# FFN down-projection: both token tiles accumulated together with half-height, row-tiled matmuls

A Trainium2 kernel in Tile, reviewed for correctness before it was run.

## The reference

~~~python
import math
import jax, jax.numpy as jnp
from jax import lax
import numpy as np
D_MODEL = 1024
BATCH = 1
SEQ = 256
DEPTH = 2
D_MIX = D_MODEL
SSD_INNER = D_MIX // 2
SSD_HEAD_DIM = 64
SSD_HEADS = SSD_INNER // SSD_HEAD_DIM
SSD_GROUPS = 2
SSD_STATE = 128
SSD_CONV = 4
SSD_CHUNK = 128
SSD_XBC = SSD_INNER + 2 * SSD_GROUPS * SSD_STATE
POOL_WIDTH = D_MIX // 4
POOL_GROUPS = 4
POOL_GROUP_DIM = POOL_WIDTH // POOL_GROUPS
ATTN_WIDTH = D_MIX - SSD_INNER - POOL_WIDTH
ATTN_HEAD_DIM = 64
ATTN_HEADS = ATTN_WIDTH // ATTN_HEAD_DIM
ROPE_DIM = ATTN_HEAD_DIM // 4
ROPE_THETA = 500000.0
MOBA_BLOCK = 256
MOBA_TOPK = 3
MOBA_QCHUNK = 64
D_FF = 2816
RMS_EPS = 1e-6
OFF_Z = 0
OFF_XBC = OFF_Z + SSD_INNER
OFF_DT = OFF_XBC + SSD_XBC
OFF_POOL = OFF_DT + SSD_HEADS
OFF_Q = OFF_POOL + POOL_WIDTH
OFF_K = OFF_Q + ATTN_WIDTH
OFF_V = OFF_K + ATTN_WIDTH
IN_COLS = OFF_V + ATTN_WIDTH
kernel_name = "hymba_ssd_pool_moba_macaron"
def _rmsnorm(x, g):
    x32 = x.astype(jnp.float32)
    y = x32 * lax.rsqrt(jnp.mean(x32 * x32, axis=-1, keepdims=True) + RMS_EPS)
    return y.astype(x.dtype) * g
def _swiglu(h, wg, wu, wd):
    return (jax.nn.silu(h @ wg) * (h @ wu)) @ wd
def _partial_rope(t, pos):
    half = ROPE_DIM // 2
    inv_freq = ROPE_THETA ** (-jnp.arange(0, ROPE_DIM, 2, dtype=jnp.float32) / ROPE_DIM)
    ang = pos[:, None] * inv_freq[None, :]
    cos = jnp.cos(ang)[None, :, None, :]
    sin = jnp.sin(ang)[None, :, None, :]
    t32 = t[..., :ROPE_DIM].astype(jnp.float32)
    x1, x2 = t32[..., :half], t32[..., half:]
    rot = jnp.concatenate([x1 * cos - x2 * sin, x2 * cos + x1 * sin], axis=-1).astype(t.dtype)
    return jnp.concatenate([rot, t[..., ROPE_DIM:]], axis=-1)
def _ssd_chunked(xdt, dA, Bm, Cm):
    b, S, H, P = xdt.shape
    G = SSD_GROUPS
    HG = H // G
    N = Bm.shape[-1]
    L = SSD_CHUNK
    nc = S // L
    x = xdt.reshape(b, nc, L, G, HG, P)
    a = dA.reshape(b, nc, L, G, HG).transpose(0, 3, 4, 1, 2)
    Bc = Bm.reshape(b, nc, L, G, N)
    Cc = Cm.reshape(b, nc, L, G, N)
    a_cs = jnp.cumsum(a, axis=-1)
    causal = jnp.tril(jnp.ones((L, L), dtype=bool))
    seg = jnp.exp(jnp.where(causal, a_cs[..., :, None] - a_cs[..., None, :], -jnp.inf))
    cb = jnp.einsum('bclgn,bcsgn->bgcls', Cc, Bc)
    y_diag = jnp.einsum('bgcls,bghcls,bcsghp->bclghp', cb, seg, x)
    decay_in = jnp.exp(a_cs[..., -1:] - a_cs)
    states = jnp.einsum('bclgn,bghcl,bclghp->bcghpn', Bc, decay_in, x)
    chunk_decay = jnp.exp(a_cs[..., -1])
    def step(h, inp):
        st, dec = inp
        return h * dec[..., None, None] + st, h
    h0 = jnp.zeros(states.shape[:1] + states.shape[2:], states.dtype)
    _, prev = lax.scan(step, h0, (jnp.moveaxis(states, 1, 0), jnp.moveaxis(chunk_decay, -1, 0)))
    prev = jnp.moveaxis(prev, 0, 1)
    y_off = jnp.einsum('bclgn,bcghpn,bghcl->bclghp', Cc, prev, jnp.exp(a_cs))
    return (y_diag + y_off).reshape(b, S, H, P)
def _ssd_mixer(z, xbc, dt_raw, conv_w, conv_b, dt_bias, a_log, d_skip, norm_g):
    b, S, C = xbc.shape
    xbc = lax.conv_general_dilated(
        xbc, conv_w[:, None, :], window_strides=(1,), padding=[(SSD_CONV - 1, 0)],
        dimension_numbers=('NWC', 'WIO', 'NWC'), feature_group_count=C)
    xbc = jax.nn.silu(xbc + conv_b)
    gn = SSD_GROUPS * SSD_STATE
    xs = xbc[..., :SSD_INNER].reshape(b, S, SSD_HEADS, SSD_HEAD_DIM)
    Bm = xbc[..., SSD_INNER:SSD_INNER + gn].reshape(b, S, SSD_GROUPS, SSD_STATE)
    Cm = xbc[..., SSD_INNER + gn:].reshape(b, S, SSD_GROUPS, SSD_STATE)
    dt = jax.nn.softplus((dt_raw + dt_bias).astype(jnp.float32))
    A = -jnp.exp(a_log.astype(jnp.float32))
    y = _ssd_chunked(xs * dt[..., None], dt * A, Bm, Cm)
    y = y + d_skip[:, None] * xs
    y = y.reshape(b, S, SSD_INNER).astype(z.dtype)
    return _rmsnorm(y * jax.nn.silu(z), norm_g)
def _pool_mixer(u, pool_w, pool_scale):
    S = u.shape[1]
    c = jnp.cumsum(u.astype(jnp.float32), axis=1)
    t = jnp.arange(1, S + 1, dtype=jnp.float32)
    outs = []
    for g in range(POOL_GROUPS):
        w = 2 ** (g + 1)
        sl = slice(g * POOL_GROUP_DIM, (g + 1) * POOL_GROUP_DIM)
        cg = c[..., sl]
        shifted = jnp.pad(cg, ((0, 0), (w, 0), (0, 0)))[:, :S]
        mean = (cg - shifted) / jnp.minimum(t, float(w))[None, :, None]
        outs.append(jnp.einsum('bsc,cd->bsd', (mean - u[..., sl]).astype(u.dtype), pool_w[g]))
    return jnp.concatenate(outs, axis=-1) * pool_scale
def _moba_attention(q, k, v):
    b, S, H, Dh = q.shape
    q = q.transpose(0, 2, 1, 3)
    k = k.transpose(0, 2, 1, 3)
    v = v.transpose(0, 2, 1, 3)
    nb = -(-S // MOBA_BLOCK)
    sp = nb * MOBA_BLOCK
    topk = min(MOBA_TOPK, nb)
    pad = ((0, 0), (0, 0), (0, sp - S), (0, 0))
    k_pad = jnp.pad(k, pad)
    v_pad = jnp.pad(v, pad)
    kb = k_pad.reshape(b, H, nb, MOBA_BLOCK, Dh)
    vb = v_pad.reshape(b, H, nb, MOBA_BLOCK, Dh)
    k_mean = jnp.mean(kb.astype(jnp.float32), axis=3)
    gate = jnp.einsum('bhsd,bhnd->bhsn', q.astype(jnp.float32), k_mean)
    q_blk = jnp.arange(S) // MOBA_BLOCK
    past = jnp.arange(nb)[None, :] < q_blk[:, None]
    gate = jnp.where(past, gate, -jnp.inf)
    _, sel = lax.top_k(gate, topk)
    sel_valid = sel < q_blk[None, None, :, None]
    nq = S // MOBA_QCHUNK
    def chunks(t):
        return jnp.moveaxis(t.reshape((b, H, nq, MOBA_QCHUNK) + t.shape[3:]), 2, 0)
    bidx = jnp.arange(b)[:, None, None, None]
    hidx = jnp.arange(H)[None, :, None, None]
    scale = Dh ** -0.5
    def attend(args):
        qi, si, vi, ci = args
        start = ci * MOBA_QCHUNK
        q_pos = start + jnp.arange(MOBA_QCHUNK)
        kg = kb[bidx, hidx, si]
        vg = vb[bidx, hidx, si]
        s_sel = jnp.einsum('bhqd,bhqkjd->bhqkj', qi, kg).astype(jnp.float32) * scale
        s_sel = jnp.where(vi[..., None], s_sel, -jnp.inf).reshape(b, H, MOBA_QCHUNK, topk * MOBA_BLOCK)
        own = (start // MOBA_BLOCK) * MOBA_BLOCK
        ko = lax.dynamic_slice_in_dim(k_pad, own, MOBA_BLOCK, axis=2)
        vo = lax.dynamic_slice_in_dim(v_pad, own, MOBA_BLOCK, axis=2)
        s_own = jnp.einsum('bhqd,bhjd->bhqj', qi, ko).astype(jnp.float32) * scale
        k_pos = own + jnp.arange(MOBA_BLOCK)
        s_own = jnp.where(k_pos[None, :] <= q_pos[:, None], s_own, -jnp.inf)
        p = jax.nn.softmax(jnp.concatenate([s_sel, s_own], axis=-1), axis=-1).astype(v.dtype)
        p_sel = p[..., :topk * MOBA_BLOCK].reshape(b, H, MOBA_QCHUNK, topk, MOBA_BLOCK)
        return (jnp.einsum('bhqkj,bhqkjd->bhqd', p_sel, vg)
                + jnp.einsum('bhqj,bhjd->bhqd', p[..., topk * MOBA_BLOCK:], vo))
    out = lax.map(attend, (chunks(q), chunks(sel), chunks(sel_valid), jnp.arange(nq)))
    out = jnp.moveaxis(out, 0, 2).reshape(b, H, S, Dh)
    return out.transpose(0, 2, 1, 3).reshape(b, S, H * Dh)
def _hybrid_mixer(h, w_in, conv_w, conv_b, dt_bias, a_log, d_skip, ssd_norm, pool_w, pool_scale, w_out):
    b, S, _ = h.shape
    proj = h @ w_in
    z = proj[..., OFF_Z:OFF_XBC]
    xbc = proj[..., OFF_XBC:OFF_DT]
    dt_raw = proj[..., OFF_DT:OFF_POOL]
    u = proj[..., OFF_POOL:OFF_Q]
    pos = jnp.arange(S, dtype=jnp.float32)
    q = _partial_rope(proj[..., OFF_Q:OFF_K].reshape(b, S, ATTN_HEADS, ATTN_HEAD_DIM), pos)
    k = _partial_rope(proj[..., OFF_K:OFF_V].reshape(b, S, ATTN_HEADS, ATTN_HEAD_DIM), pos)
    v = proj[..., OFF_V:IN_COLS].reshape(b, S, ATTN_HEADS, ATTN_HEAD_DIM)
    y_ssd = _ssd_mixer(z, xbc, dt_raw, conv_w, conv_b, dt_bias, a_log, d_skip, ssd_norm)
    y_pool = _pool_mixer(u, pool_w, pool_scale).astype(h.dtype)
    y_attn = _moba_attention(q, k, v)
    return jnp.concatenate([y_ssd, y_pool, y_attn], axis=-1) @ w_out
def setup_inputs(seed: int = 0) -> dict:
    key = jax.random.key(seed)
    ks = jax.random.split(key, 24)
    f32 = jnp.float32
    def nrm(k, shape, fan_in):
        return jax.random.normal(k, shape, f32) * fan_in ** -0.5
    def gain(k, shape):
        return 1.0 + 0.05 * jax.random.normal(k, shape, f32)
    u_dt = jax.random.uniform(ks[9], (DEPTH, SSD_HEADS), f32)
    dt0 = jnp.exp(u_dt * (math.log(0.1) - math.log(0.001)) + math.log(0.001))
    dt_bias = dt0 + jnp.log(-jnp.expm1(-dt0))
    a_log = jnp.log(jax.random.uniform(ks[10], (DEPTH, SSD_HEADS), f32, 1.0, 16.0))
    return {
        "x": jax.random.normal(ks[0], (BATCH, SEQ, D_MODEL), f32),
        "ff1_norm_pre": gain(ks[1], (DEPTH, D_MODEL)),
        "ff1_w_gate": nrm(ks[2], (DEPTH, D_MODEL, D_FF), D_MODEL),
        "ff1_w_up": nrm(ks[3], (DEPTH, D_MODEL, D_FF), D_MODEL),
        "ff1_w_down": nrm(ks[4], (DEPTH, D_FF, D_MODEL), D_FF),
        "ff1_norm_post": gain(ks[5], (DEPTH, D_MODEL)),
        "mix_norm_pre": gain(ks[6], (DEPTH, D_MODEL)),
        "w_in": nrm(ks[7], (DEPTH, D_MODEL, IN_COLS), D_MODEL),
        "conv_w": nrm(ks[8], (DEPTH, SSD_CONV, SSD_XBC), SSD_CONV),
        "conv_b": 0.01 * jax.random.normal(ks[11], (DEPTH, SSD_XBC), f32),
        "dt_bias": dt_bias,
        "a_log": a_log,
        "d_skip": gain(ks[12], (DEPTH, SSD_HEADS)),
        "ssd_norm": gain(ks[13], (DEPTH, SSD_INNER)),
        "pool_w": nrm(ks[14], (DEPTH, POOL_GROUPS, POOL_GROUP_DIM, POOL_GROUP_DIM), POOL_GROUP_DIM),
        "pool_scale": gain(ks[15], (DEPTH, POOL_WIDTH)),
        "w_out": nrm(ks[16], (DEPTH, D_MIX, D_MODEL), D_MIX),
        "mix_norm_post": gain(ks[17], (DEPTH, D_MODEL)),
        "ff2_norm_pre": gain(ks[18], (DEPTH, D_MODEL)),
        "ff2_w_gate": nrm(ks[19], (DEPTH, D_MODEL, D_FF), D_MODEL),
        "ff2_w_up": nrm(ks[20], (DEPTH, D_MODEL, D_FF), D_MODEL),
        "ff2_w_down": nrm(ks[21], (DEPTH, D_FF, D_MODEL), D_FF),
        "ff2_norm_post": gain(ks[22], (DEPTH, D_MODEL)),
    }
def reference(x, ff1_norm_pre, ff1_w_gate, ff1_w_up, ff1_w_down, ff1_norm_post,
              mix_norm_pre, w_in, conv_w, conv_b, dt_bias, a_log, d_skip, ssd_norm,
              pool_w, pool_scale, w_out, mix_norm_post,
              ff2_norm_pre, ff2_w_gate, ff2_w_up, ff2_w_down, ff2_norm_post):
    h = x
    for l in range(DEPTH):
        f = _swiglu(_rmsnorm(h, ff1_norm_pre[l]), ff1_w_gate[l], ff1_w_up[l], ff1_w_down[l])
        h = h + 0.5 * _rmsnorm(f, ff1_norm_post[l])
        m = _hybrid_mixer(_rmsnorm(h, mix_norm_pre[l]), w_in[l], conv_w[l], conv_b[l], dt_bias[l],
                          a_log[l], d_skip[l], ssd_norm[l], pool_w[l], pool_scale[l], w_out[l])
        h = h + _rmsnorm(m, mix_norm_post[l])
        f = _swiglu(_rmsnorm(h, ff2_norm_pre[l]), ff2_w_gate[l], ff2_w_up[l], ff2_w_down[l])
        h = h + 0.5 * _rmsnorm(f, ff2_norm_post[l])
    return h
_drawn_inputs = setup_inputs
def setup_inputs(seed=0):
    import zlib
    import numpy as np
    out = dict(_drawn_inputs(seed))
    spreads = {}
    factors = {'conv_b': 4.859}
    for name, (base, spread) in spreads.items():
        noise = np.random.default_rng([zlib.crc32(name.encode()), seed]).standard_normal(out[name].shape)
        drawn = base * np.exp(spread * noise) if base else spread * noise
        out[name] = __import__('jax').numpy.asarray(drawn.astype(out[name].dtype))
    for name, factor in factors.items():
        out[name] = (out[name] * factor).astype(out[name].dtype)
    return out
~~~

## The kernel before

This version passed the check below.

Parts that the change does not touch are left out, as marked.

~~~python
import math
from contextlib import ExitStack
import numpy as np
import concourse.bass as bass
import concourse.tile as tile
from concourse import mybir
from concourse._compat import with_exitstack
F32 = mybir.dt.float32
F32R = mybir.dt.float32r
BF16 = mybir.dt.bfloat16
AF = mybir.ActivationFunctionType
ALU = mybir.AluOpType
AX = mybir.AxisListType
P = 128
D = 1024
S = 256
NT = S // P
DEPTH = 2
KD = D // P
FF = 2816
NU = FF // 256
HEADS = 8
EPS = 1e-6
UNIT = 2048
QDT = 264
RAW_BUFS = 4
SPLIT_BUFS = 5
TAIL = 4
FIRST, QUADS, PAIRS = (0, 1), (2, 5, 8), (4, 7, 10)
C_ID, C_U, C_SGT, C_NEG, C_CNT, C_CS = 0, 128, 256, 384, 512, 1024
C_ALL = C_CS + 2 * 32
V_CW, V_CB, V_PS, V_PW = 0, 32, 40, 42
V_ALL = V_PW + 256
R_DTB, R_AL, R_DS, R_SN = 0, 8, 16, 24
R_ALL = R_SN + 512
class Weights:
    def __init__(self, nc, rawp, splitp):
        self.nc, self.rawp, self.splitp = nc, rawp, splitp
        self.units, self.raw, self.jobs, self.parts = [], {}, [], {}
        self.loaded = self.live = self.split = self.held = 0
    def unit(self, src, cols=UNIT):
        self.units.append((src, cols))
        return len(self.units) - 1
    def job(self, unit, sum_of=None, free=(), pieces=2, add=None):
        self.jobs.append((unit, sum_of, free, pieces, add))
        return len(self.jobs) - 1
    def plan(self, src, cols=UNIT, pieces=2):
        u = self.unit(src, cols)
        return self.job(u, free=(u,), pieces=pieces)
    def load(self, pieces=1):
        i = self.loaded
        src, cols = self.units[i]
        t = self.rawp.tile([P, KD * QDT], F32, tag="raw", name=f"raw{i}")
# ... lines 54 to 62 left out
    def split_next(self, only=None):
# ... lines 64 to 66 left out
        if i not in self.parts:
            self.parts[i] = [self.splitp.tile([P, KD * QDT], F32R, tag=x, name=f"{x}{i}") for x in ("hi", "lo")]
        hi, lo = self.parts[i]
        step = cols // pieces
        for c in range(0, cols, step):
            if only and c // step not in only:
                continue
            s = slice(c, c + step)
            if sum_of:
                x, op, y = sum_of
                nc.vector.tensor_tensor(raw[:, s], self.raw[x][:, s], self.raw[y][:, s], op=op)
                if add and c + step == cols:
                    nc.gpsimd.dma_start(self.raw[add[0]][:, :cols], add[1], accum_op=ALU.add)
            nc.scalar.activation(hi[:, s], raw[:, s], AF.Copy)
            nc.vector.tensor_tensor(lo[:, s], raw[:, s], hi[:, s].bitcast(F32), op=ALU.subtract)
        if only and pieces - 1 not in only:
            return
        for v in free:
# ... lines 85 to 87 left out
        self.held += 1
    def pump(self):
        while True:
            if self.loaded < len(self.units) and self.live < RAW_BUFS:
                self.load()
            elif self.split < len(self.jobs) and self.held < SPLIT_BUFS and self.ready():
                self.split_next()
            else:
                return
    def get(self, i):
        while i >= self.split:
            assert self.held < SPLIT_BUFS, (i, self.held)
# ... lines 100 to 103 left out
        return self.parts[i]
    def done(self, i):
        del self.parts[i]
        self.held -= 1
@with_exitstack
def hybrid_trunk_kernel(ctx: ExitStack, tc: tile.TileContext, a, out: bass.AP):
    nc = tc.nc
    consts = ctx.enter_context(tc.tile_pool(name="consts", bufs=1))
    rawp = ctx.enter_context(tc.tile_pool(name="rawp", bufs=RAW_BUFS))
    splitp = ctx.enter_context(tc.tile_pool(name="splitp", bufs=SPLIT_BUFS))
    tmp = ctx.enter_context(tc.tile_pool(name="tmp", bufs=1))
    small = ctx.enter_context(tc.tile_pool(name="small", bufs=6))
    psum = ctx.enter_context(tc.tile_pool(name="psum", bufs=4, space=bass.MemoryType.PSUM))
    ids = iter(range(10**6))
    def buf(dtype=F32, n=512, tag="t"):
        return tmp.tile([P, n], dtype, tag=tag, name=f"{tag}{next(ids)}", bufs={"t": 22, "n": 8}[tag])
    def tiny(n):
        return small.tile([P, n], F32, tag=f"s{n}", name=f"s{next(ids)}", bufs=2 if n > 64 else 12)
    def bank(tag="wk"):
        return psum.tile([P, 512], F32, tag=tag, name=f"{tag}{next(ids)}")
    def banks2():
        return [bank("acc"), bank("acc")]
    W = Weights(nc, rawp, splitp)
    h = consts.tile([P, NT, D], F32, name="h")
# ... lines 128 to 132 left out
    cst = consts.tile([P, C_ALL], F32, name="cst")
    ident = consts.tile([P, P], F32, name="ident")
# ... lines 135 to 139 left out
    halfexp = consts.tile([P, 1], F32, name="halfexp")
    nc.gpsimd.memset(halfexp, -0.5)
    after_r = consts.tile([P, P], F32R, name="after_r")
    ident_b, neg_b = (consts.tile([P, P], BF16, name=f"b{i}") for i in range(2))
# ... lines 144 to 149 left out
    for _ in range(6):
        nc.tensor.matmul(warm, zeros[:, :P], zeros, start=True, stop=True)
    def more_constants():
        nc.sync.dma_start(cst, a["consts"])
# ... lines 154 to 156 left out
    gains = consts.tile([P, 2, D], F32, name="gains")
    xT = [consts.tile([P, KD, S], F32R, name=f"xT{i}") for i in range(2)]
# ... lines 159 to 161 left out
    def split_into(dst, at, src_f32):
        hi, lo = dst[0][at], dst[1][at]
        split_into.last = nc.scalar.activation(hi, src_f32, AF.Copy)
        nc.vector.tensor_tensor(lo, src_f32, hi.bitcast(F32), op=ALU.subtract)
    def rsqrt_sum(ssq, eps):
        v, r = tiny(1), tiny(1)
        nc.vector.tensor_scalar(v, ssq[0], eps, None, op0=ALU.add)
        for s in ssq[1:]:
            w = tiny(1)
            nc.scalar.activation(w, s, AF.Identity, bias=v)
            v = w
        nc.gpsimd.tensor_tensor(r, v, halfexp, op=ALU.pow)
        return r
    def square_sum(x, n, gain=1.0):
        junk, ssq = buf(BF16, 512, "n"), tiny(1)
        nc.scalar.activation(junk, x, AF.Square, scale=1.0 / (gain * math.sqrt(n)), accum_out=ssq)
        return ssq
    def post(t, f, gain, store=None):
        fg = [buf(tag="n"), buf(tag="n")]
        def scaled(i):
            nc.vector.tensor_tensor(fg[i], f[i], gains[:, 1, i * 512 : (i + 1) * 512], op=ALU.mult)
        ssq = [square_sum(f[0], D, gain)]
        scaled(0)
        ssq.append(square_sum(f[1], D, gain))
        r = rsqrt_sum(ssq, EPS / (gain * gain))
        scaled(1)
        for i in range(2):
            s = slice(i * 512, (i + 1) * 512)
            nc.vector.scalar_tensor_tensor(h[:, t, s], fg[i], r, h[:, t, s], op0=ALU.mult, op1=ALU.add)
            if store:
                store(t, s)
    def pre_scale(t, gain=None):
        r = rsqrt_sum([square_sum(h[:, t, i * 512 : (i + 1) * 512], D) for i in range(2)], EPS)
        xn = [buf(tag="n"), buf(tag="n")]
        for i in range(2):
            s = slice(i * 512, (i + 1) * 512)
            nc.vector.scalar_tensor_tensor(xn[i], h[:, t, s], r, gain[i] if gain else gains[:, 0, s], op0=ALU.mult, op1=ALU.mult)
        return xn
    def pre_turn(t, xn, left=None, late=False):
        turned = []
        for i in range(2):
            ps = bank()
            for k in range(4):
                nc.tensor.transpose(ps[:, k * P : (k + 1) * P], xn[i][:, k * P : (k + 1) * P], ident)
            at = (slice(None), slice(4 * i, 4 * i + 4), slice(t * P, (t + 1) * P))
            split_into(xT, at, ps.rearrange("p (k n) -> p k n", k=4))
            turned.append(ps)
        def keep():
            for i in range(2):
                left[i] = buf()
                nc.scalar.activation(left[i], turned[i], AF.Copy)
        if left is None:
            return
        if t == 0:
            return keep if late else keep()
        def part(name, x):
            left[name] = (buf(F32R, tag="n"), buf(F32R, tag="n"))
            split_into(left[name], (slice(None), slice(None)), x)
            left[name] = [y.rearrange("p (k n) -> p k n", k=4) for y in left[name]]
        s1, s3 = buf(), buf()
        x11, x12 = left.pop(0), left.pop(1)
        nc.scalar.activation(s1, turned[1], AF.Copy)
        nc.vector.tensor_tensor(s1, turned[0], s1, op=ALU.subtract)
        part("S1", s1)
        nc.vector.tensor_tensor(s3, x11, turned[0], op=ALU.subtract)
        nc.vector.tensor_tensor(x11, s1, x11, op=ALU.subtract)
        part("S2", x11)
        part("S3", s3)
        nc.vector.tensor_tensor(x12, x12, x11, op=ALU.add)
        part("S4", x12)
        for i, (name, k, t_) in enumerate((("X11", 0, 0), ("X12", 4, 0), ("X22", 4, 1))):
            left[name] = [x[:, k : k + 4, t_ * P : (t_ + 1) * P] for x in xT]
    def mm_feat(ps, u, c, x=xT, ncols=256):
        hi, lo = (w[:, : KD * ncols].rearrange("p (k n) -> p k n", k=KD) for w in W.get(u))
        s = slice(c, c + P)
        for i, (w, y) in enumerate(((hi, x[0]), (hi, x[1]), (lo, x[0]))):
            for k in range(KD):
                nc.tensor.matmul(ps, w[:, k, s], y[:, k, :], start=i == 0 and k == 0, stop=i == 2 and k == KD - 1)
    def mm_tok(ps, u, t, ncols=256):
        hi, lo = (w[:, : KD * ncols].rearrange("p (k n) -> p k n", k=KD) for w in W.get(u))
        s = slice(t * P, (t + 1) * P)
        for i, (x, w) in enumerate(((xT[0], hi), (xT[0], lo), (xT[1], hi))):
            for k in range(KD):
                nc.tensor.matmul(ps, x[:, k, s], w[:, k, :], start=i == 0 and k == 0, stop=i == 2 and k == KD - 1)
    def mm_half(ps, us, t, pin=False):
        for h, u in enumerate(us):
            hi, lo = (w[:, :UNIT].rearrange("p (k n) -> p k n", k=4) for w in W.get(u))
            x = [y[:, 4 * h : 4 * h + 4, t * P : (t + 1) * P] for y in xT]
            parts = [(k, i) for i in range(3) for k in range(4)]
            for n, (k, i) in enumerate(parts):
                y, w = ((x[0], hi), (x[0], lo), (x[1], hi))[i]
                m = nc.tensor.matmul(ps, y[:, k, :], w[:, k, :], start=h == 0 and n == 0,
                                     stop=h == 1 and n == len(parts) - 1)
                if pin:
                    tc.keep_in_program_order(m)
            if t == NT - 1:
                W.done(u)
    def mm_rows(acc, u, t, xs, first, last):
        hi, lo = (w[:, :UNIT].rearrange("p (j n) -> p j n", j=2) for w in W.get(u))
        s = slice(t * P, (t + 1) * P)
        xh, xl = (x.rearrange("p (j n) -> p j n", j=2) for x in xs)
        parts = [(j, i, b) for i in range(3) for j in range(2) for b in range(2)]
        if last:
            parts.sort(key=lambda p: p[2])
        for j, i, b in parts:
            x, w = ((xh, hi), (xh, lo), (xl, hi))[i]
            nc.tensor.matmul(acc[b], x[:, j, s], w[:, j, b * 512 : (b + 1) * 512],
                             start=first and j == 0 and i == 0, stop=last and j == 1 and i == 2)
    def plan_ffn(l, n):
        p = {}
        def down(i):
            p["d", i] = W.plan(a[f"ff{n}_d"][l, i])
        def pair(i):
            for k in "gu":
                p[k, i] = W.plan(a[f"ff{n}_{k}"][l, PAIRS.index(i)])
        for i in range(2):
            for k in range(2):
                p["f", i, k] = W.plan(a[f"ff{n}_f"][l, 2 * i + k], pieces=4)
        before = list(FIRST)
        for i in range(2, NU):
            if i in PAIRS:
                pair(i)
                for b in before:
                    down(b)
                before = [i]
            elif i in QUADS:
                src = a[f"ff{n}_q"][l, QUADS.index(i)]
                g1, u1, u2 = (W.unit(src[k]) for k in (0, 1, 3))
                p["g1", i] = W.job(g1)
                p["T1", i] = W.job(g1, (g1, ALU.add, u1), add=(u1, src[3]))
                p["T2", i] = W.job(g1, (g1, ALU.add, u2))
                p["T3", i] = W.job(u1, free=(u1,))
                late = i == QUADS[-1]
                if not late:
                    down(before[0])
                g2 = W.unit(src[2])
                p["g2", i] = W.job(g2)
                for b in before[1:]:
                    down(b)
                p["T4", i] = W.job(g1, (g1, ALU.add, g2), free=(g1, g2))
                p["u2", i] = W.job(u2, free=(u2,))
                if late:
                    down(before[0])
                before = [i, i + 1]
        for b in before:
            down(b)
        return p
    def gate(pg, pu):
        s = buf()
        nc.scalar.activation(s, pg, AF.Silu)
        hf = buf()
        nc.vector.tensor_tensor(hf, pu, s, op=ALU.mult)
        return hf
    def ffn_first(t, p, pin=False):
        ps = [bank(), bank()]
        for i in range(2):
            mm_half(ps[i], [p["f", i, k] for k in range(2)], t, pin)
        hf = gate(*ps)
        W.pump()
        return hf
    def turn_h(t, hf, hT):
        ps = bank()
        for k in range(4):
            nc.tensor.transpose(ps[:, k * P : (k + 1) * P], hf[:, k * P : (k + 1) * P], ident)
        ps = ps.rearrange("p (k n) -> p k n", k=4)
        for i in range(2):
            dst = [x.rearrange("p (j n) -> p j n", j=2) for x in hT[i]]
            split_into(dst, (slice(None), slice(None), slice(t * P, (t + 1) * P)), ps[:, 2 * i : 2 * i + 2, :])
    def ffn_pair(i, p, turn):
        pg, pu = bank(), bank()
        for ps, k in ((pg, "g"), (pu, "u")):
            for j in range(2):
                mm_feat(ps[:, j * 256 : (j + 1) * 256], p[k, i], j * P)
            W.done(p[k, i])
            turn(1 if k == "g" else 0)
        hf = gate(pg, pu)
        hT = (buf(F32R), buf(F32R))
        split_into(hT, (slice(None), slice(None)), hf)
        W.pump()
        return hT
    def product(ps, left, job, first):
        hi, lo = (w[:, :UNIT].rearrange("p (k n) -> p k n", k=4) for w in W.get(job))
        parts = [(k, i) for i in range(3) for k in range(4)]
        for n, (k, i) in enumerate(parts):
            x, w = ((left[0], hi), (left[0], lo), (left[1], hi))[i]
            nc.tensor.matmul(ps, x[:, k, :], w[:, k, :], start=first and n == 0, stop=n == len(parts) - 1,
                             skip_group_check=not first)
        W.done(job)
    def ffn_quad(i, p, left, turn, downs):
        late = i == QUADS[-1]
        turn(0)
        pa = bank()
        product(pa, left["X11"], p["g1", i], True)
        w2 = buf()
        nc.scalar.activation(w2, pa, AF.Copy)
        pc = bank()
        product(pc, left["S1"], p["T1", i], True)
        h1 = buf()
        nc.scalar.activation(h1, pc, AF.Copy)
        turn(1)
        W.pump()
        pb = bank()
        product(pb, left["S2"], p["T2", i], True)
        nc.vector.tensor_tensor(w2, pb, w2, op=ALU.add)
        nc.vector.tensor_tensor(pc, pc, w2, op=ALU.subtract)
        W.pump()
        pd = bank()
        product(pd, left["S3"], p["T3", i], True)
        nc.vector.tensor_tensor(pd, pd, w2, op=ALU.add)
        nc.vector.tensor_tensor(h1, h1, pd, op=ALU.subtract)
        W.pump()
        if not late:
            downs[0]()
        product(pa, left["X12"], p["g2", i], False)
        h0 = buf()
        nc.scalar.activation(h0, pa, AF.Silu)
        W.pump()
        for f in downs[1:]:
            f()
        product(pd, left["X22"], p["T4", i], False)
        nc.scalar.activation(w2, pd, AF.Silu)
        nc.vector.tensor_tensor(h1, h1, w2, op=ALU.mult)
        W.pump()
        product(pc, left["S4"], p["u2", i], False)
        nc.vector.tensor_tensor(h0, pc, h0, op=ALU.mult)
        W.pump()
        if late:
            downs[0]()
        return [h0, h1]
    def ffn(l, n, p, gain, turned, left, next_left, before_next, last, later=None):
        acc = [None, None]
        hT = {}
        hf = [ffn_first(0, p, pin=later is not None)]
        turned()
        hf.append(ffn_first(1, p))
        def down(i, t):
            if acc[t] is None:
                acc[t] = banks2()
            mm_rows(acc[t], p["d", i], t, hT[i], i == 0, i == NU - 1)
        def both(i):
            down(i, 0)
            if i < NU - TAIL:
                down(i, 1)
                W.done(p["d", i])
                W.pump()
        before = list(FIRST)
        for i in range(2, NU):
            if i not in QUADS + PAIRS:
                continue
            if hf:
                for b in before:
                    hT[b] = (buf(F32R), buf(F32R))
            def turn(t):
                if hf:
                    turn_h(t, hf[t], [hT[b] for b in before])
            if i in PAIRS:
                hT[i] = ffn_pair(i, p, turn)
                for b in before:
                    both(b)
                hf, before = None, [i]
            else:
                hf = ffn_quad(i, p, left, turn, [lambda b=b: both(b) for b in before])
                before = [i, i + 1]
            if later:
                later()
                later = None
        for b in before:
            both(b)
        post(0, acc[0], gain, before_next if last else None)
        xn0 = None if last else before_next(0)
        for i in range(NU - TAIL, NU):
            if i == NU - 1 and not last:
                pre_turn(0, xn0, left=next_left)
            down(i, 1)
            W.done(p["d", i])
        if last:
            post(1, acc[1], gain, before_next)
            return None
        post(1, acc[1], gain)
        xn1 = before_next(1)
        W.pump()
        return lambda: pre_turn(1, xn1, left=next_left)
    def plan_mix(l):
        p = {"q": W.plan(a["w_qdt"][l], KD * QDT, pieces=4)}
        for k in range(2):
            p["kv", k] = W.plan(a["w_kvz"][l, k], pieces=4)
        for i, k in enumerate(("B", "C", "x0", "x1", "u")):
            p[k] = W.plan(a["w_in"][l, i], pieces=2 if i else 4)
        for k in range(2):
            p["z", k] = W.plan(a["w_kvz"][l, 2 + k])
        for i, k in enumerate(("wa", "wp", "ws0", "ws1")):
            p[k] = W.plan(a["w_out"][l, i])
        return p
    def mixer(l, p, turned, next_left, before_next):
        vec = small.tile([P, V_ALL], F32, tag="vec", name=f"vec{l}", bufs=1)
        nc.sync.dma_start(vec, a["vec"][l])
        row = small.tile([P, R_ALL], F32, tag="row", name=f"row{l}", bufs=1)
        nc.sync.dma_start(row, a["row"][l : l + 1, :].to_broadcast([P, R_ALL]))
        qk, v, dtr = [], [], small.tile([P, NT, HEADS], F32, tag="dtr", name=f"dtr{l}", bufs=1)
        def first(t):
            pq, pkv = bank(), bank()
            last = t == NT - 1
            mm_tok(pq[:, :QDT], p["q"], t, QDT)
            last and W.done(p["q"])
            mm_half(pkv, [p["kv", k] for k in range(2)], t)
            c = buf()
            nc.scalar.activation(c[:, :256], pq[:, :256], AF.Copy)
            nc.vector.tensor_tensor(dtr[:, t, :], pq[:, 256:QDT], row[:, R_DTB : R_DTB + HEADS], op=ALU.add)
            nc.scalar.activation(c[:, 256:], pkv[:, :256], AF.Copy)
            w = buf(n=256)
            nc.scalar.activation(w, pkv[:, 256:], AF.Copy)
            cs = cst[:, C_CS + 16 * t : C_CS + 16 * t + 16].rearrange("p (a b) -> p a b", a=2)
            cos = cs[:, 0:1, :].to_broadcast([P, 8, 8])
            sin = cs[:, 1:2, :].to_broadcast([P, 8, 8])
            c3 = c.rearrange("p (g d) -> p g d", d=64)
            x1, x2 = c3[:, :, 0:8], c3[:, :, 8:16]
            rt = tiny(256).rearrange("p (a g d) -> p a g d", a=4, d=8)
            for n, (x, m) in enumerate(((x1, cos), (x2, sin), (x2, cos), (x1, sin))):
                nc.vector.tensor_tensor(rt[:, n], x, m, op=ALU.mult)
            nc.vector.tensor_tensor(x1, rt[:, 0], rt[:, 1], op=ALU.subtract)
            nc.vector.tensor_tensor(x2, rt[:, 2], rt[:, 3], op=ALU.add)
            qk.append(c)
            v.append(w)
        first(0)
        turned()
        first(1)
        W.pump()
        n16 = NT * HEADS
        x16 = dtr.rearrange("p a b -> p (a b)")
        ea = tiny(24)
        e, negA = ea[:, :16], ea[:, 16:]
        nc.vector.scalar_tensor_tensor(e, x16, -1.0, x16, op0=ALU.mult, op1=ALU.min)
        nc.vector.tensor_copy(negA, row[:, R_AL : R_AL + HEADS])
        nc.scalar.activation(ea, ea, AF.Exp)
        z, z2, q = tiny(16), tiny(16), tiny(16)
        nc.vector.tensor_scalar(z, e, 2.0, None, op0=ALU.add)
        nc.vector.reciprocal(z, z)
        nc.vector.tensor_tensor(z, z, e, op=ALU.mult)
        nc.vector.tensor_tensor(z2, z, z, op=ALU.mult)
        nc.vector.tensor_scalar(q, z2, 1.0 / 17, None, op0=ALU.mult)
        for k in (15, 13, 11, 9, 7, 5, 3):
            nc.vector.scalar_tensor_tensor(q, q, 1.0 / k, z2, op0=ALU.add, op1=ALU.mult)
        nc.vector.scalar_tensor_tensor(q, q, 1.0, z, op0=ALU.add, op1=ALU.mult)
        nc.vector.tensor_scalar(z, x16, 0.0, None, op0=ALU.max)
        dt = small.tile([P, NT, HEADS], F32, tag="dt", name=f"dt{l}", bufs=1)
        nc.vector.scalar_tensor_tensor(dt.rearrange("p a b -> p (a b)"), q, 2.0, z, op0=ALU.mult, op1=ALU.add)
        dA = small.tile([P, NT, HEADS], F32, tag="dA", name=f"dA{l}", bufs=1)
        for t in range(NT):
            nc.vector.scalar_tensor_tensor(dA[:, t, :], dt[:, t, :], -1.0, negA, op0=ALU.mult, op1=ALU.mult)
        def segments(c, g):
            ps = bank("acc")
            for i in range(2):
                nc.tensor.matmul(ps, after_r, parts[c, g][i], start=i == 0, stop=i == 1)
            decay[c, g] = buf(tag="n")
            return nc.scalar.activation(decay[c, g], ps, AF.Exp)
        conv = {}
        def taps(name, tile0):
            ps = bank()
            acc = buf()
            for j in range(2):
                mm_feat(ps[:, j * 256 : (j + 1) * 256], p[name], j * P)
            W.done(p[name])
            o, x = ([t[:, j * 256 : (j + 1) * 256] for j in range(2)] for t in (acc, ps))
            cw = [vec[:, V_CW + 4 * (tile0 + j) : V_CW + 4 * (tile0 + j) + 4] for j in range(2)]
# ... lines 526 to 536 left out
        accB = taps("B", 4)
        W.pump()
        turn = []
        for w in range(2):
            ps = bank("acc")
            for pr in range(2):
                for t in range(NT):
                    nc.tensor.transpose(ps[:, pr * 256 + t * P : pr * 256 + (t + 1) * P],
                                        qk[t][:, w * 256 + pr * P : w * 256 + (pr + 1) * P], ident)
            c = buf()
# ... lines 547 to 549 left out
        dAr = [small.tile([P, NT, HEADS], F32R, tag=f"dAr{i}", name=f"dAr{i}_{l}", bufs=1) for i in range(2)]
        split_into(dAr, (slice(None), slice(None), slice(None)), dA)
        blocks = [(c, g) for c in range(NT) for g in range(2)]
        parts, decay = {}, {}
        for c, g in blocks:
# ... lines 555 to 561 left out
        accC = taps("C", 6)
        s0, s1 = banks2(), banks2()
        for j in range(2):
            for ps, n, at in ((s0[j], P, 0), (s1[j], 2 * P, P)):
                for pr in range(2):
                    nc.tensor.matmul(ps[:, pr * n + at : pr * n + at + P], ident_b, neg_b, start=pr == 0, stop=False,
                                     skip_group_check=True)
        for pr in range(2):
            for s, n, q0 in ((s0, P, 0), (s1, 2 * P, P)):
                for j in range(2):
                    r = slice(j * 64, (j + 1) * 64)
                    nc.tensor.matmul(s[j][:, pr * n : (pr + 1) * n], qT[r, pr * 256 + q0 : pr * 256 + q0 + P],
                                     kT[r, pr * 256 : pr * 256 + n], start=False, stop=True, skip_group_check=True)
        def softmax(ps, n):
            pr_ = [buf(n=2 * n) for _ in range(2)]
# ... lines 577 to 592 left out
        ps = bank("acc")
        nc.tensor.matmul(ps[:, :HEADS], after, dA[:, 0, :], start=True, stop=True)
        nc.tensor.matmul(ps[:, HEADS : 2 * HEADS], upper, dA[:, 1, :], start=True, stop=True)
        edge = small.tile([P, 2, HEADS], F32, tag="edge", name=f"edge{l}", bufs=1)
        nc.scalar.activation(edge.rearrange("p a b -> p (a b)"), ps[:, : 2 * HEADS], AF.Exp)
        nc.vector.tensor_tensor(edge[:, 0, :], edge[:, 0, :], dt[:, 0, :], op=ALU.mult)
        W.pump()
        accx = taps("x0", 0)
        for c, g in blocks:
# ... lines 602 to 604 left out
        act("x0", accx)
        W.pump()
        cbs = []
        for g in range(2):
            B_, C_ = conv["B"][:, g * 256 : (g + 1) * 256], conv["C"][:, g * 256 : (g + 1) * 256]
            ps = bank("acc")
            nc.tensor.matmul(ps[:, : 2 * P], B_[:, :P], C_, start=True, stop=True)
            nc.tensor.matmul(ps[:, 2 * P : 3 * P], B_[:, P:], C_[:, P:], start=True, stop=True)
            c = buf(n=384).rearrange("p (b n) -> p b n", b=3)
            ps = ps[:, :384].rearrange("p (b n) -> p b n", b=3)
# ... lines 615 to 622 left out
        act("x1", accx)
        W.pump()
        pT0 = [None, None]
        for j in range(2):
            ps = bank("acc")
            for pr in range(2):
                nc.tensor.transpose(ps[:, pr * 256 : pr * 256 + P], p0[j][:, pr * P : (pr + 1) * P], ident)
                nc.tensor.transpose(ps[:, pr * 256 + P : (pr + 1) * 256], p1[j][:, pr * 256 : pr * 256 + P], ident)
            pT0[j] = buf()
            nc.scalar.activation(pT0[j], ps, AF.Copy)
        ps = bank("acc")
        for j in range(2):
            for pr in range(2):
                nc.tensor.transpose(ps[:, (2 * j + pr) * P : (2 * j + pr + 1) * P],
                                    p1[j][:, pr * 256 + P : (pr + 1) * 256], ident)
        pT1 = buf()
        nc.scalar.activation(pT1, ps, AF.Copy)
        pu = bank()
        for j in range(2):
            mm_feat(pu[:, j * 256 : (j + 1) * 256], p["u"], j * P)
        W.done(p["u"])
        u = buf()
        nc.scalar.activation(u, pu, AF.Copy)
        W.pump()
        def pool_means():
            w = buf()
# ... lines 649 to 668 left out
        def rows_out(ps, scale=None):
            dst = (buf(F32R), buf(F32R))
            if scale is None:
                split_into(dst, (slice(None), slice(None)), ps)
            else:
# ... lines 674 to 680 left out
        for pr in range(2):
            for j in range(2):
                hd = 2 * pr + j
                o = po[j * 64 : (j + 1) * 64, pr * 256 : (pr + 1) * 256]
                nc.tensor.matmul(o, v[0][:, hd * 64 : (hd + 1) * 64], pT0[j][:, pr * 256 : (pr + 1) * 256],
                                 start=True, stop=False)
                nc.tensor.matmul(o[:, P:], v[1][:, hd * 64 : (hd + 1) * 64],
                                 pT1[:, (2 * j + pr) * P : (2 * j + pr + 1) * P], start=False, stop=True)
        y_attn = rows_out(po)
        def zed(t):
# ... lines 691 to 693 left out
            nc.scalar.activation(sz, ps, AF.Silu)
            W.pump()
            return sz
        xdt, xD = [], []
# ... lines 698 to 702 left out
        def turn_x(t):
            ps = bank()
            for j in range(4):
                nc.tensor.transpose(ps[:, j * P : (j + 1) * P],
                                    conv[f"x{j // 2}"][:, (j % 2) * 256 + t * P : (j % 2) * 256 + (t + 1) * P], ident)
            xdt.append(by_head(buf(), ps, dt[:, t, :]))
# ... lines 709 to 711 left out
        def carry():
            po = bank("acc")
            for g in range(2):
                s = slice(g * 256, (g + 1) * 256)
                nc.tensor.matmul(po[:, s], cbs[g][:, 1, :], off[0][:, s], start=True, stop=True)
            o = by_head(buf(), po, edge[:, 1, :])
            nc.vector.tensor_tensor(xD[1], xD[1], o, op=ALU.add)
        def scan(t):
            ps = bank()
            for hd in range(HEADS):
                s = slice(hd * 64, (hd + 1) * 64)
                n = hd % 4
                nc.tensor.matmul(ps[:, s], decay[t, hd // 4][:, n * P : (n + 1) * P], xdt[t][:, s], start=True, stop=True)
            return ps
        y_ssd = [(buf(F32R), buf(F32R)) for _ in range(2)]
# ... lines 727 to 734 left out
        def gated_turn(t, yn):
            ps = bank()
            for k in range(4):
                nc.tensor.transpose(ps[:, k * P : (k + 1) * P], yn[:, k * P : (k + 1) * P], ident)
            ps = ps.rearrange("p (k n) -> p k n", k=4)
            for i in range(2):
# ... lines 741 to 752 left out
        for j in range(2):
            nc.tensor.matmul(pp[:, j * 256 : (j + 1) * 256], pw[:, j, :], d[:, j, :], start=True, stop=True)
        y_pool = rows_out(pp, vec[:, V_PS : V_PS + 2])
        y1 = scan(1)
        yn1 = gated(1, y1, sz1)
        acc = [banks2(), banks2()]
        mm_rows(acc[0], p["wa"], 0, y_attn, True, False)
        gated_turn(0, yn0)
        mm_rows(acc[0], p["wp"], 0, y_pool, False, False)
        mm_rows(acc[0], p["ws0"], 0, y_ssd[0], False, False)
        mm_rows(acc[0], p["ws1"], 0, y_ssd[1], False, True)
        gated_turn(1, yn1)
        post(0, acc[0], 1.0)
        xn0 = before_next(0)
        mm_rows(acc[1], p["wa"], 1, y_attn, True, False)
        W.done(p["wa"])
        mm_rows(acc[1], p["wp"], 1, y_pool, False, False)
        W.done(p["wp"])
        mm_rows(acc[1], p["ws0"], 1, y_ssd[0], False, False)
        W.done(p["ws0"])
        pre_turn(0, xn0, left=next_left)
        mm_rows(acc[1], p["ws1"], 1, y_ssd[1], False, True)
        W.done(p["ws1"])
        post(1, acc[1], 1.0)
        xn1 = before_next(1)
        W.pump()
        return lambda: pre_turn(1, xn1, left=next_left)
    plans = []
# ... lines 781 to 784 left out
    nc.sync.dma_start(h[:, 1, :], a["x"][P:, :])
    gain = banks2()
    for i in range(2):
        nc.tensor.matmul(gain[i], ones, grow[i], start=True, stop=True)
    xn0 = pre_scale(0, gain)
    left = {}
    W.split_next((0,))
    keep = pre_turn(0, xn0, left=left, late=True)
    with tc.issue_after(split_into.last.ins):
        W.split_next((1, 2, 3))
        keep()
        xn1 = pre_scale(1, gain)
        W.pump()
    turned = lambda: pre_turn(1, xn1, left=left)
    def later():
# ... lines 800 to 802 left out
    for l in range(DEPTH):
# ... lines 804 to 815 left out
        end = l == DEPTH - 1
        turned = ffn(l, 1, f1, 0.5, turned, left, None, step(1), False, None if l else later)
        left = {}
        turned = mixer(l, mx, turned, left, step(2))
        left, now = None if end else {}, left
        turned = ffn(l, 2, f2, 0.5, turned, now, left, store if end else step(3), end)
def _constants():
# ... lines 823 to 833 left out
    ang = np.arange(S, dtype=np.float32)[:, None] * freq[None, :]
    for k in range(NT):
        c[:, C_CS + 16 * k : C_CS + 16 * k + 8] = np.cos(ang[k * P : (k + 1) * P])
        c[:, C_CS + 16 * k + 8 : C_CS + 16 * k + 16] = np.sin(ang[k * P : (k + 1) * P])
    return c
def _layout(inp):
    f = {k: np.asarray(v) for k, v in inp.items()}
    def cols(w):
        L, _, n = w.shape
        w = w.reshape(L, KD, P, n // 256, 256).transpose(0, 3, 2, 1, 4)
        return np.ascontiguousarray(w).reshape(L, n // 256, P, UNIT)
    def rows(w):
        L, n, _ = w.shape
        w = w.reshape(L, n // 256, 2, P, D).transpose(0, 1, 3, 2, 4)
        return np.ascontiguousarray(w).reshape(L, n // 256, P, UNIT)
    d = {"x": np.ascontiguousarray(f["x"].reshape(S, D)), "consts": _constants()}
    def half(x):
        return x.reshape(DEPTH, 2, 4, P, 512).transpose(0, 1, 3, 2, 4).reshape(DEPTH, 2, P, UNIT)
    def quads(g, u):
        q = []
        for i in QUADS:
            for h in range(2):
                for w in (g, u):
                    x = w[:, h * 512 : (h + 1) * 512, i * 256 : i * 256 + 512]
                    q.append(x.reshape(DEPTH, 4, P, 512).transpose(0, 2, 1, 3).reshape(DEPTH, P, UNIT))
        return np.stack(q, axis=1).reshape(DEPTH, len(QUADS), 4, P, UNIT)
    for n in (1, 2):
        g, u = f[f"ff{n}_w_gate"], f[f"ff{n}_w_up"]
# ... lines 862 to 887 left out
def kernel(**inputs):
    import concourse.bacc as _bacc
    import concourse.tile as _tile
    from concourse.bass_utils import run_bass_kernel_spmd as _run
    nc = _bacc.Bacc("TRN2", target_bir_lowering=False, num_devices=1, dynamic_dma_scratch_size=1024)
    arrays, aps = {}, {}
    for name, x in _layout(inputs).items():
        x = np.ascontiguousarray(x)
        arrays[f"in_{name}"] = x
        aps[name] = nc.dram_tensor(f"in_{name}", x.shape, mybir.dt.from_np(x.dtype), kind="ExternalInput").ap()
    out = nc.dram_tensor("out_0", (S, D), F32, kind="ExternalOutput").ap()
# ... lines 899 to 903 left out
~~~

## The change

For the first seven down-projection units, the two token tiles are no longer computed one after the other with 128-row matmuls. A new routine, `mm_rows_both`, cuts the contraction into two 64-row halves and alternates them between the token tiles, so that most neighbouring matmuls sit on different halves of the PE array and all write different PSUM banks. Weight loading and streaming can then overlap across the two row tiles. The last four units keep the old full-height path, so that tile 0 can still finish early.

~~~diff
--- before.py
+++ after.py
@@ -266,8 +266,22 @@
         for j, i, b in parts:
             x, w = ((xh, hi), (xh, lo), (xl, hi))[i]
             nc.tensor.matmul(acc[b], x[:, j, s], w[:, j, b * 512 : (b + 1) * 512],
                              start=first and j == 0 and i == 0, stop=last and j == 1 and i == 2)
+    def mm_rows_both(acc, u, xs, first):
+        hi, lo = (w[:, :UNIT].rearrange("p (j n) -> p j n", j=2) for w in W.get(u))
+        xh, xl = (x.rearrange("p (j n) -> p j n", j=2) for x in xs)
+        for i in range(3):
+            x, w = ((xh, hi), (xl, hi), (xh, lo))[i]
+            for j in range(2):
+                begin = first and i == 0 and j == 0
+                for flip in range(2):
+                    for b in range(2):
+                        for t in range(NT):
+                            r = (t + flip) % 2 * 64
+                            nc.tensor.matmul(acc[t][b], x[r : r + 64, j, t * P : (t + 1) * P],
+                                             w[r : r + 64, j, b * 512 : (b + 1) * 512], start=begin and flip == 0,
+                                             stop=False, skip_group_check=True)
     def plan_ffn(l, n):
         p = {}
         def down(i):
             p["d", i] = W.plan(a[f"ff{n}_d"][l, i])
@@ -398,13 +412,17 @@
             if acc[t] is None:
                 acc[t] = banks2()
             mm_rows(acc[t], p["d", i], t, hT[i], i == 0, i == NU - 1)
         def both(i):
-            down(i, 0)
-            if i < NU - TAIL:
-                down(i, 1)
-                W.done(p["d", i])
-                W.pump()
+            if i >= NU - TAIL:
+                down(i, 0)
+                return
+            for t in range(NT):
+                if acc[t] is None:
+                    acc[t] = banks2()
+            mm_rows_both(acc, p["d", i], hT[i], i == 0)
+            W.done(p["d", i])
+            W.pump()
         before = list(FIRST)
         for i in range(2, NU):
             if i not in QUADS + PAIRS:
                 continue
~~~

## The check

The check is the build for the chip, then a run in the instruction-level simulator with its race detector on. The run must end, and the outputs must be finite and agree with the reference within bounds. The ways it can end:

A. it passes
B. a data race: two accesses to the same memory (SBUF, PSUM or DRAM) that nothing orders, a PSUM bank conflict among them
C. a semaphore race: a wait that different increments can meet, or an increment or clear that is not ordered with a wait and can change what the wait sees
D. deadlock or hang: instructions wait on each other for ever, whether the build finds the cycle, the simulator stops, or the run times out
E. NaN or inf turns up in an output or on the way
F. wrong values: finite, but they differ from the reference by more than the check allows
G. a read of memory that was never written or still holds another tile's data, or an access out of bounds
H. the build refuses the kernel: no space, an operand or instruction that the hardware rules do not allow, or a check of the builder such as low-precision accumulation
I. the chip stops the program with an error

## The review, before the run

**Coverage of the sum.** In `mm_rows_both`, `r = (t + flip) % 2 * 64` gives t=0 rows 0 then 64, and t=1 rows 64 then 0. Each `acc[t][b]` therefore receives both halves once for every (i, j). The operand pairs are (xh,hi), (xl,hi), (xh,lo), the same three as in `mm_rows`. That makes 48 half-height matmuls instead of 24 full ones, with the same result up to fp32 addition order.

**Start flags.** `begin` holds only for unit 0, i=0, j=0, and `start=begin and flip == 0` fires once per bank. That is t=0 at r=0 and t=1 at r=64, each over all 128 output partitions and 512 columns. Flip=1 then accumulates onto set bits. `both(0)` is called before every other `both`, because FIRST is (0, 1) and downs run in that order.

**Stop flags.** NU=11 and TAIL=4, so units 0–6 take the new path and 7–10 use `mm_rows` with `first` false. `stop` comes at i=10 for each tile. `acc[0]` and `acc[1]` are both set before any `down(i, …)` runs.

**Row tiles on one bank.** The Trainium skill's PSUM page says that matmuls from different row tiles must not write one bank × quadrant at the same time. Naming banks by (t,b), each (i, j) group issues:
- r0→00, r64→10
- r0→01, r64→11
- r64→00, r0→10
- r64→01, r0→11

Concurrent pairs never share a bank. Bank 00 goes from r0 (1st) to r64 (5th). The 3rd matmul, also on r0, starts only after the 1st has streamed, and the TensorE page says matmuls start and end in program order. The next group opens r0→00 while r64 is at most still on 01. If the scheduler delayed t=1, the remaining order r0→00, r0→01, r64→00, r64→01 would still keep concurrent writes on different banks.

**PSUM slots.** Tag "acc" has 4 banks and the four accumulators use all of them. The startup `gain` pair is read by `pre_scale`, which feeds `xT` and `left`. The mixer's `acc[1]` is read by `post(1, …)`, before the next `turned`. All are released ahead of the products that precede `both(0)`. First-write order is 00, 10, 01, 11, with no cycle.

**Readiness of x.** `ffn_quad` calls `turn(0)` and `turn(1)` before any down, and `ffn_pair` turns both before its downs. The old `both` read the same two halves, so no unwritten columns are read.

**Weight slots.** `W.done` and `W.pump` still run once per unit for i<7, after the last reader. Units 7–10 are still released in the tail loop. Counts against `SPLIT_BUFS` are unchanged.

**Shapes.** x is [64,128] and w is [64,512]. Both start at the same partition, 0 or 64, and the output fills one bank. Row-tiled operands starting at 64 already occur in the attention scores (`qT[r, …]`, `kT[r, …]`), but the dtype of `qT` and `kT` is not shown.

**Least trusted: group bookkeeping and dtype.** The new matmuls open the group with `skip_group_check=True`. The later `mm_rows` calls continue it with `start=False` and no skip. Elsewhere a group opened under the skip is also finished under it. If the skip leaves no record of the open group, the first `mm_rows` at unit 7 would be refused. If it suppresses only the complaint, it passes. The shown code also has no other half-height F32R matmul, so a builder rule about row groups for that dtype cannot be excluded.

A detector that orders PE writes only through shared rows or semaphores could flag the 1st against the 5th write of a bank. The in-order start and Tile's same-bank tracking argue against that.

**Numerics.** The terms are unchanged, so drift is at rounding level.

Chances: A 61%, B 13%, C 1%, D 3%, E 1%, F 4%, G 2%, H 14%, I 1%.

Forecast: A

## The result

The version failed with a data race.

~~~text
PsumBankConflict: PSUM bank conflict (core 0): PE WRITE(acc61_516) and the earlier PE WRITE(acc61_516) both use PSUM bank 6, partitions 0-31, and nothing orders them: the earlier instruction is PE instruction #159 and engine PE is only synchronized with PE instructions through #130. PSUM collision: two Tensor Engine matmuls from different row tiles (stationary operands at SBUF partitions 0 and 64, tiling mode 64x128) write the same PSUM bank quadrant (partitions 0-127 and 0-127) without ordering. The PE array runs different row tiles of one tiling mode concurrently; on trn2 this is NRT error 1004 (PSUM_COLLISION) at 4 or more fp32 columns per matmul and silently wrong sums at 1-2 columns. Order the two with a semaphore wait, or put them on different banks. (neuron-cc's scheduler fences such pairs, in a pass concourse does not run; Tile serializes the accesses to each PSUM bank.)
Prior Instruction I-520 :  PE Matmult wait:S[Activation_49]>=48 out=[dt.float32@acc61_516_set:[[512, 128], [1, 512]]] in=[dt.float32r@hi8_392_set:[[2112, 64], [1, 512]], dt.float32r@t49_400_set:[[512, 64], [1, 128]]] start_tensor_calc=True stop_tensor_calc=False tile_size=(64, 128) tile_position=(0, 0) 
Current Instruction I-524 :  PE Matmult out=[dt.float32@acc61_516_set:[[512, 128], [1, 512]]] in=[dt.float32r@hi8_392_set+135168:[[2112, 64], [1, 512]], dt.float32r@t49_400_set+32768:[[512, 64], [1, 128]]] start_tensor_calc=False stop_tensor_calc=False tile_size=(64, 128) tile_position=(64, 0) 
~~~

## Why

The fault is in `mm_rows_both`: `r = (t + flip) % 2 * 64` feeds the same accumulator bank `acc[t][b]` first from one row half and then from the other. Nothing waits in between.

The message can be placed in the loop.
- `hi8` is the split of job 8. Counting jobs in `plan_ffn`, the four "f" jobs are 0–3, the first quad's g1, T1, T2 and T3 are 4–7, and `down(before[0])` is 8. This assumes that the first FFN's plan begins at job 0. So `hi8` is down unit 0, the only unit with `first` true.
- I-520 has `start_tensor_calc=True` and `tile_position=(0, 0)`. That is i=0, j=0, flip=0, t=0. Its moving operand starts at column 0, so b=0.
- I-524 reads at offset 135168 = 64 × 2112 in `hi8` and 32768 = 64 × 512 in `t49`. Both mean partition 64 and column 0. That is flip=1, t=0, b=0, the same bank.

The loop issues eight matmuls per (i, j), with `t` innermost, then `b`, then `flip`. The fifth is the first one's bank again, from the other row tile, and 520 + 4 = 524 agrees.

Both are PE instructions, and I-524 carries no wait. The detector knows PE to be synchronized with PE only through #130, while the earlier write is #159. Program order on PE does not count as order here, because the array runs different row tiles of one mode concurrently. The pair is the first of its kind. By the loop, each bank changes row half inside every group and again on entering the next one, for units 0–6.

The kernel before has no such pair in `mm_rows`: its matmuls take all 128 rows, so there is one row tile. Its attention scores do use 64-row operands, but there `r = slice(j * 64, (j + 1) * 64)` goes with bank `s[j]`. Of the 64-row matmuls, each of those banks sees one row half only (the mask matmuls with `ident_b` and `neg_b` that open it are not sliced by rows), and that version passed.

No repair is shown. The smallest one the evidence supports is to drop the row halves: delete the `flip` loop and `r`, and use `x[:, j, t * P : (t + 1) * P]` with `w[:, j, …]`, `start=begin` and no `skip_group_check=True`, as in `mm_rows`. The merged order over both token tiles can stay. This removes the cause, since no two row tiles remain, but gives up the row-tile overlap (not run).

The tool offers a semaphore wait between the two halves or different banks. A wait would be a cure, at the price of stalls (not run). Separate banks per half would need eight accumulators, while tags "acc" and "wk" already take four banks each, the whole of PSUM. `tc.keep_in_program_order` alone would not be expected to help: going by its name it fixes the order of issue, and the detector does not take that as order between row tiles (not run).

Coverage of the sum, the start flags and the rewritten `both` have nothing to do with this message. The half-height F32R matmul was built and reached the simulator. The build did not refuse the `mm_rows` calls that continue a group opened under `skip_group_check=True`. Whether the values are right, and whether a check made during the run would object to those calls, is not settled, because the run ended at unit 0.

## On a chip

The hazard is real on the chip. The Trainium skill's PSUM page reports that colliding TensorE writes from different row tiles of one tiling mode into one bank × quadrant raise error 1004 at four or more fp32 columns, and these have 512. Whether this spacing, with one matmul to another bank in the first row tile and two in the second between the two writes, would actually overlap on silicon is shown by nothing here; the code has no wait that forbids it.

## The review in hindsight

The review found the exact pair and then dismissed it. It wrote "Bank 00 goes from r0 (1st) to r64 (5th)" and named "the 1st against the 5th write of a bank" as what a detector could flag.

The step that failed is "The in-order start and Tile's same-bank tracking argue against that." It took program order on PE, and a timing argument about which matmuls overlap, as an ordering between row tiles. It also assumed that Tile's bank tracking would put a wait between two TensorE matmuls.

The page it cited for the row-tile rule also says that it is up to software to synchronize different row tiles on one bank, and `mm_rows_both` contains no wait. The review cited the attention scores as precedent for half-height operands. It did not notice that `s[j]` ties the 64-row matmuls of each bank to one row half, while `r = (t + flip) % 2 * 64` sends both halves to every bank.

The check runs a race detector, so "concurrent pairs never share a bank" was the wrong test. The right one was whether anything orders the two writes. The work on coverage and start flags is not contradicted by the run.

## What to carry to other kernels

When a contraction is split into row tiles, list for each PSUM bank which row tiles write it. An interleaving that only spaces such writes apart in time is not a synchronization. The pattern that passed in this kernel gives the two row halves different banks, as the attention scores do with `s[j]`.
